# A change to a kernel

A Trainium2 kernel in raw Bass. Each change is traced through the code before it is run; then its result is given, and at the end why.

## The inputs

From the reference program:

~~~python
D_MODEL = 2048
BATCH = 1
SEQ = 256
DEPTH = 1
HEAD_DIM = 128
N_ATTN_HEADS = 8
ATTN_WIDTH = N_ATTN_HEADS * HEAD_DIM
CONV_CHANNELS = D_MODEL - ATTN_WIDTH
CONV_GROUPS = 8
MIX_WIDTH = ATTN_WIDTH + CONV_CHANNELS
IN_COLS = 3 * ATTN_WIDTH + 2 * CONV_CHANNELS
MOBA_BLOCK = 256
MOBA_TOPK = 3
Q_CHUNK = 64
CONV_WIDTH = 31
D_FF = 4 * D_MODEL
RMS_EPS = 1e-6
LN_EPS = 1e-5
DEPTH_2 = 2
GRID_W = 64
CTX_LEN = 256
HALF_DIM = HEAD_DIM // 2
AXIS_FREQS = HEAD_DIM // 4
ROPE_THETA = 10000.0
N_HEADS_A = 8
N_KV_A = 2
N_HEADS_B = 8
N_KV_B = 2
G_A = N_HEADS_A // N_KV_A
G_B = N_HEADS_B // N_KV_B
Q_BLOCK = 128
WINDOW = 128
BAND = Q_BLOCK + 2 * WINDOW
ATTN_SCALE = HEAD_DIM ** -0.5
NEG_INF = -1e30
Q_W = (N_HEADS_A + N_HEADS_B) * HEAD_DIM
KV_A_W = N_KV_A * HEAD_DIM
KV_B_W = N_KV_B * HEAD_DIM
KV_W = 2 * KV_A_W + 2 * KV_B_W
ATTN_WIDTH_2 = Q_W
EVEN_IN = Q_W + KV_W + ATTN_WIDTH_2
POOL_WIDTH = D_MODEL
POOL_SIZES = (2, 4, 8, 16)
N_POOL_GROUPS = len(POOL_SIZES)
EPS = 1e-6
def setup_inputs(seed=0):
    out = dict(first_inputs(seed))
    for name, value in second_inputs(seed + 1).items():
        if name != "x":
            out[name + "_2"] = value
    return out
def setup_inputs(seed=0):
    import zlib
    import numpy as np
    out = dict(_drawn_inputs(seed))
    spreads = {}
    factors = {'g_mix_pre': 2.945,
     'b_glu': 3.598,
     'ln_conv_g': 3.406,
     'ln_conv_b': 4.214,
     'g_mix_post': 3.649,
     'g_ffn_pre': 4.186,
     'g_ffn_post': 4.714,
     'ev_mod_b_2': 3.235,
     'ev_pre_g_2': 5.105,
     'ev_post_g_2': 22.478,
     'ev_q_norm_2': 8.0,
     'ev_k_norm_2': 8.0,
     'ev_sink_2': 8.0,
     'od_mod_b_2': 4.494,
     'od_pre_g_2': 4.745,
     'od_post_g_2': 23.053,
     'od_pool_scale_2': 3.255}
    for name, (base, spread) in spreads.items():
        noise = np.random.default_rng([zlib.crc32(name.encode()), seed]).standard_normal(out[name].shape)
        drawn = base * np.exp(spread * noise) if base else spread * noise
        out[name] = __import__('jax').numpy.asarray(drawn.astype(out[name].dtype))
    for name, factor in factors.items():
        out[name] = (out[name] * factor).astype(out[name].dtype)
    return out
~~~

## The kernel

This version passes the check below. Parts that the changes do not touch are left out, as marked.

~~~python
import math
from contextlib import ExitStack
import numpy as np
import concourse.bass as bass
import concourse.mybir as mybir
F32 = mybir.dt.float32
F32R = mybir.dt.float32r
ACT = mybir.ActivationFunctionType
ALU = mybir.AluOpType
AX = mybir.AxisListType
P = 128
T = 256
TT = T // P
D = 2048
KT = D // P
BW = 512
NBLK = D // BW
STEPS = 8
KPS = KT // STEPS
SLOTS = 4
FT = BW // P
# ... lines 22 to 26 left out
SCALE = HD ** -0.5
RMS_EPS = 1e-6
LN_EPS = 1e-5
POOL_PAD = 16
POOL_SIZES = (2, 4, 8, 16)
# ... lines 32 to 38 left out
BLOCK, ACC = {}, {}
_b = _a = 0
for _name, _nb, _na in PRODUCTS:
    BLOCK[_name], ACC[_name] = _b, _a
# ... lines 43 to 52 left out
MOD_VECTORS = dict(MOD_UNITS)
# ... lines 54 to 67 left out
_c = 0
for _name, _n in COLS:
# ... lines 70 to 76 stand in the diff
def build_program(nc, io, out):
    weights = {n: io[n].rearrange("(t p) n -> p t n", p=P)
               for n in ("w_in", "w_out", "w_ff1", "w_ff2", "ev_w_in", "ev_w_out", "od_w_in", "od_w_out", "od_pool_w")}
# ... lines 80 to 82 left out
    with ExitStack() as ctx:
        def sb(name, shape, dt=F32):
            return ctx.enter_context(nc.sbuf_tensor(name, shape, dt))
        def sem(name):
            return ctx.enter_context(nc.semaphore(name))
        raw = sb("raw", [P, 4, 4, BW])
# ... lines 89 to 93 left out
        a_hi, a_lo = a_pair[:, 0], a_pair[:, 1]
# ... lines 95 to 102 left out
        silu_c = sb("silu_c", [P, 2, KT])
        neg_sink = sb("neg_sink", [P, HEADS])
        mod_part = sb("mod_part", [P, 2, 2 * P // 4])
        quad = sb("quad", [P, P // 4])
        mod_cols = sb("mod_cols", [P, 8, KT])
        root_one = sb("root_one", [P, 1])
# ... lines 109 to 115 stand in the diff
        soft = sb("soft", [P, 2, 8])
        ln_rstd = sb("ln_rstd", [P, T])
        EV_GATE, EV_SHIFT, EV_SHIFT_C, EV_SCALE, EV_SCALE_C, OD_SHIFT, OD_SCALE, OD_GATE = range(8)
        banks = ctx.enter_context(nc.psum_tensor("banks", [P, 8, 512], F32))
        aux = banks[:, 4:8, :]
# ... lines 121 to 137 left out
        Y = view(R0, TT, D)
        X = view(R1, TT, D)
# ... lines 140 to 171 left out
        CTX_PAIRS = ((0, 1, 2, 3), (4, 5, 6, 7))
# ... lines 173 to 179 left out
        mod_tmp = view(R2 + 2048, 4, T)
# ... lines 181 to 186 left out
        def col(name, i, n=1):
            c = COL[name]
            return cols[:, bass.ds(c + i, n)] if not isinstance(i, int) else cols[:, c + i:c + i + n]
# ... lines 190 to 194 left out
        raw_in = [sem(f"raw_in{q}") for q in range(4)]
# ... lines 196 to 202 left out
        mod_summed = sem("mod_summed")
        mod_cols_ready = sem("mod_cols_ready")
# ... lines 205 to 210 stand in the diff
        grow_in = sem("grow_in")
        table_in = sem("table_in")
        h_out = sem("h_out")
        silu_ready = sem("silu_ready")
        dve_self = sem("dve_self")
        ssq_ready = sem("ssq_ready")
        var_ready = sem("var_ready")
        std_ready = sem("std_ready")
        h_ready = sem("h_ready")
        scale_ready = sem("scale_ready")
        tr_done = sem("tr_done")
        norm_hi = sem("norm_hi")
        norm_tmp = sem("norm_tmp")
        rstd_row = sem("rstd_row")
        rstd_ready = sem("rstd_ready")
        a_ready = sem("a_ready")
# ... lines 227 to 280 left out
        out_done = sem("out_done")
        def span(i, n):
# ... lines 283 to 289 stand in the diff
        def _(sp):
            def gate_to_dram(i, vector):
# ... lines 292 to 297 left out
            def load_block(b, w, row_tile, column, quarters=range(4)):
                for q in quarters:
                    sp.wait_ge(split_done, 8 * b + 2 * q + 2)
                    sp.dma_start(raw[:, q], w[:, row_tile(4 * q), column]).then_inc(raw_in[q], 16)
            def rows(first=0):
                return lambda k: slice(first + k, first + k + 4)
            sp.dma_start(X[:, 0, :], io["x"][0:P, :]).then_inc(x_first[0], 16)
            for n in range(2):
# ... lines 306 to 315 stand in the diff
                    sp.dma_start(qk_gain[:, 1, :], io["k_norm"].partition_broadcast(P)).then_inc(const_in, 16)
                    sp.dma_start(table[:, 0:512], io["dist_neg"]).then_inc(table_in, 16)
# ... lines 318 to 320 left out
            W = weights["w_out"]
            for u, (column, quarter) in enumerate(OUT_UNITS):
                sp.wait_ge(split_done, 8 * BLOCK["out"] + (2 * u + 2 if u < 4 else 8 + UNIT_ENDS[u - 4]))
                sp.dma_start(raw[:, u % 4], W[:, 4 * quarter:4 * quarter + 4, BW * column:BW * (column + 1)]
                             ).then_inc(raw_in[u % 4], 16)
# ... lines 326 to 443 left out
        @block.scalar
        def _(act):
# ... lines 446 to 452 stand in the diff
            def run_ahead(b):
                split_hi(b, range(4, 8))
                split_hi(b + 1, range(4))
# ... lines 456 to 460 left out
            def sums_of_squares(src, product, tiles=range(TT)):
                for tt in tiles:
                    nc.scalar.activation(product[:, tt, :], src[:, tt, :], ACT.Square, accum_out=norm_s[:, tt:tt + 1]).then_inc(ssq_ready, 1)
            def load_root():
                nc.scalar.activation(root_one[:], ones[:, 0:1], ACT.Sqrt)
            def root(n):
                act.wait_ge(var_ready, n + 1)
                nc.scalar.activation(norm_s[:, 4:6], norm_s[:, 2:4], ACT.Sqrt).then_inc(std_ready, 1)
            def norm_scaled(m, scale, hi, pairs):
                for j in pairs:
# ... lines 471 to 476 stand in the diff
                    for k in (2 * j, 2 * j + 1):
                        if j % 2:
# ... lines 479 to 490 stand in the diff
                act.wait_ge(a_ready, KT * 3 + (2 * j - 2 if j > 1 else 0))
                for k in (2 * j, 2 * j + 1):
                    nc.scalar.activation(mod_tmp[:, k % 4, :], norm_bank(3, k), ACT.Identity, bias=mod_cols[:, EV_SHIFT_C, k:k + 1],
                                         scale=mod_cols[:, EV_SCALE_C, k:k + 1]).then_inc(norm_tmp, 1)
                act.wait_ge(norm_tmp, NORM_TMP0[3] + 2 * j + 2)
                nc.scalar.activation(b_hi[:, 2 * j:2 * j + 2, :], mod_tmp[:, 2 * j % 4:2 * j % 4 + 2, :], ACT.Copy).then_inc(norm_hi, 2)
# ... lines 497 to 505 left out
            def residual_squares(columns):
                for c in columns:
                    for tt in range(TT):
                        act.wait_ge(h_ready, TT * c + tt + 1)
# ... lines 510 to 513 left out
            for n in range(2 * TT):
                tt, part = n // 2, slice(D // 2, D // 2 + BW) if n % 2 else slice(0, D // 2)
                act.wait_ge(x_first[max(n - 1, 0)], 16)
# ... lines 517 to 530 stand in the diff
                    split_hi(b, range(4, 8))
# ... lines 532 to 534 left out
                for f in range(FT):
                    e = nc.scalar.activation(sig[:, f, :], acc[0][:, T * f:T * (f + 1)], ACT.Sigmoid,
                                             bias=col("b_glu", 8 + 4 * i + f))
# ... lines 538 to 540 left out
            def qkv_read(n):
                half, part = n // 3, n % 3
                block_done(QKV + n)
                a2 = acc[n % 2][:, :]
                if part < 2:
                    e = nc.scalar.activation(qk_T[:, HEADS * part + FT * half:HEADS * part + FT * (half + 1), :],
                                             a2.rearrange("p (f t) -> p f t", f=FT), ACT.Copy)
                else:
                    e = nc.scalar.activation(v_tok1[:, :, BW * half:BW * (half + 1)], a2.rearrange("p (t n) -> p t n", t=TT), ACT.Copy)
                e.then_inc(acc_free, 1)
# ... lines 551 to 553 left out
            def ahead1(steps):
                for f in steps:
                    if not 24 <= f < 56:
                        split_hi(QKV + 3 + f // STEPS, [f % STEPS])
                        continue
                    unit, half = OUT_STEPS[f - 24]
                    act.wait_ge(step_done, 8 * BLOCK["out"] + f - 24 + 1)
                    act.wait_ge(raw_in[unit % 4], 16 * (BLOCK["out"] + unit // 4 + 1))
                    nc.scalar.activation(w_hi[:, f % SLOTS], raw[:, unit % 4, KPS * half:KPS * half + KPS, :],
                                         ACT.Copy).then_inc(hi_ready, 1)
# ... lines 564 to 570 left out
            def head_slot1(m):
# ... lines 572 to 575 left out
                if m < HEADS:
                    act.wait_ge(neg_max, m + 1)
                    for tt in range(TT):
                        e = nc.scalar.activation(prob1[:, p, tt, :], score1[p][:, T * tt:T * (tt + 1)], ACT.Exp,
                                                 bias=soft[:, p, 2 + tt:3 + tt], scale=SCALE, accum_out=soft[:, p, 4 + tt:5 + tt])
                    e.then_inc(exp_done, 1)
                    act.wait_ge(inv_ready, m + 1)
                    for tt in range(TT):
                        nc.scalar.activation(prob1[:, p, tt, :], prob1[:, p, tt, :], ACT.Copy,
                                             scale=soft[:, p, tt:tt + 1]).then_inc(prob_ready, 1)
# ... lines 586 to 594 stand in the diff
                head_slot1(m)
            ahead1([32])
# ... lines 597 to 606 left out
            for k in range(CONV_TILES + 1):
                if k < CONV_TILES:
                    nc.scalar.activation(conv_sq[:, k, :], conv_y[:, k, :], ACT.Silu, bias=col("ln_b", k),
                                         scale=col("ln_g", k)).then_inc(conv_sq_ready, 1)
# ... lines 611 to 676 left out
            for n in range(NBLK):
# ... lines 678 to 683 left out
                for tt in range(TT):
# ... lines 685 to 689 left out
                    if n == NBLK - 1:
                        act.wait_ge(ff_squared, TT * n + tt + 1)
# ... lines 692 to 701 stand in the diff
                pair_modulated(m, scale, shift, a_hi, [5, 6])
                split_hi(block, [6])
                pair_modulated(m, scale, shift, a_hi, [7])
                split_hi(block, [7])
            first_pairs(2, b + 1, mod_cols[:, EV_SCALE, :], mod_cols[:, EV_SHIFT, :])
            def q_block(b, par, n):
                block_done(b)
                nc.scalar.activation(q_sb[n % 2], acc[par][:, :], ACT.Copy).then_inc(acc_free, 1)
# ... lines 710 to 730 left out
            for n in range(3):
                b = BLOCK["evq"] + n
                pairs = CTX_PAIRS[n] if n < 2 else ()
# ... lines 734 to 828 left out
            for n in range(4):
# ... lines 830 to 847 left out
                row_block("evo", n, (n + 1) % 2)
# ... lines 849 to 856 stand in the diff
                nc.scalar.activation(b_hi[:, FT * g:FT * (g + 1), :], pooled, ACT.Copy).then_inc(u_hi, 1)
# ... lines 858 to 907 left out
        def _(dve):
            chain = [0]
            def link(ins):
                chain[0] += 1
                ins.then_inc(dve_self, 1)
                dve.wait_ge(dve_self, chain[0])
            def split_lo(b, steps):
                for s in steps:
                    dve.wait_ge(hi_ready, 8 * b + s + 1)
                    nc.vector.tensor_tensor(w_lo[:, s % SLOTS], raw[:, s // 2, KPS * (s % 2):KPS * (s % 2) + KPS, :],
                                            w_hi[:, s % SLOTS].bitcast(F32), ALU.subtract).then_inc(split_done, 1)
            def run_ahead(b, between=None):
                for m in range(4):
                    split_lo(b + (m >= 2), (4, 5) if m == 0 else (6, 7) if m == 1 else (0, 1) if m == 2 else (2, 3))
                    if between:
                        between(m)
# ... lines 924 to 947 left out
            def halves(unit, h0, n):
                for h in range(h0, h0 + n):
                    mod_step(unit, h // 2, h % 2)
            def three(unit, kt0):
                return lambda m: halves(unit, 2 * kt0 + (0, 2, 3, 5)[m], (2, 1, 2, 1)[m])
            def each(unit, h0, counts):
                return lambda m: halves(unit, h0 + sum(counts[:m]), counts[m])
# ... lines 955 to 972 left out
            ff_temp = [table[:], table[:]]
# ... lines 974 to 979 left out
            def mean_eps(n, total, result, meanwhile=None):
                nc.vector.tensor_scalar(norm_s[:, 2:4], total, 1.0 / D, RMS_EPS, ALU.mult, ALU.add).then_inc(var_ready, 1)
                if meanwhile:
                    meanwhile()
                dve.wait_ge(std_ready, n + 1)
                link(nc.vector.reciprocal(result, norm_s[:, 4:6]))
            def token_diagonals():
                for tt in range(TT):
                    nc.vector.tensor_scalar(token_diag[:, tt, :], ident[:], norm_s[:, 6 + tt:7 + tt], None,
# ... lines 989 to 996 stand in the diff
                for j in pairs:
                    tmp = mod_tmp[:, 2 * j % 4:2 * j % 4 + 2, :]
                    dve.wait_ge(norm_hi, KT * m + 2 * j + 2)
                    if j % 2:
                        if j > 1:
                            dve.wait_ge(a_ready, KT * m + 2 * j - 2)
                        for k in range(2):
                            n = 2 * j + k
                            e = nc.vector.tensor_scalar(tmp[:, k, :], norm_bank(m, n), scale[:, n:n + 1], shift[:, n:n + 1],
                                                        ALU.mult, ALU.add)
# ... lines 1007 to 1017 stand in the diff
                add_to_residual([3])
                pairs(2)
# ... lines 1020 to 1034 left out
            dve.sem_inc(head_out, 2)
            for tt in range(TT):
                part = slice(D // 2 + BW, D)
# ... lines 1038 to 1041 left out
            dve.wait_ge(ssq_ready, 2 * TT)
            link(nc.vector.tensor_reduce(norm_s[:, 0:2], ssq_part[:, :, 0:3], AX.X, ALU.add))
# ... lines 1044 to 1060 stand in the diff
                    pair, t, c = o // (2 * TAPS), o % (2 * TAPS) // 2, o % 2
                    ct = 2 * pair + c
                    src, y, w = conv_in[:, ct, t:t + T], conv_y[:, ct, :], col("w_dw", TAPS * ct + t)
                    if t == 0:
                        e = nc.vector.tensor_scalar(y, src, w, col("b_dw", ct), ALU.mult, ALU.add)
                    else:
                        dve.wait_ge(conv_tap, o - 1)
                        e = nc.vector.scalar_tensor_tensor(y, src, w, y, ALU.mult, ALU.add)
                    e.then_inc(conv_tap, 1)
                tap_now[0] += n
            for i in range(2):
# ... lines 1072 to 1083 stand in the diff
                    e = nc.vector.scalar_tensor_tensor(conv_in[:, FT * i + f, PAD:HPAD], acc[1][:, T * f:T * (f + 1)],
                                                       col("b_glu", FT * i + f), sig[:, f, :], ALU.add, ALU.mult)
# ... lines 1086 to 1091 left out
            def ahead1(f):
                if not 24 <= f < 56:
                    split_lo(QKV + 3 + f // STEPS, [f % STEPS])
                    return
                unit, half = OUT_STEPS[f - 24]
                dve.wait_ge(hi_ready, 8 * BLOCK["out"] + f - 24 + 1)
                nc.vector.tensor_tensor(w_lo[:, f % SLOTS], raw[:, unit % 4, KPS * half:KPS * half + KPS, :],
                                        w_hi[:, f % SLOTS].bitcast(F32), ALU.subtract).then_inc(split_done, 1)
# ... lines 1100 to 1112 left out
            def head_slot1(m):
# ... lines 1114 to 1116 left out
                if m < HEADS:
                    dve.wait_ge(exp_done, m + 1)
                    nc.vector.reciprocal(soft[:, p, 0:2], soft[:, p, 4:6]).then_inc(inv_ready, 1)
                if m < HEADS - 1:
                    softmax1(m + 1)
# ... lines 1122 to 1128 stand in the diff
                    if m < 7:
                        conv_taps((CONV_TILES * TAPS - tap_now[0]) // (7 - m))
# ... lines 1131 to 1136 left out
            nc.vector.tensor_scalar(ln_rstd[:], ln_mean, 1.0 / 1024, None, ALU.mult).then_inc(ln_centre, 1)
            dve.wait_ge(ln_centre, 1)
            nc.vector.tensor_tensor(conv_y, conv_y, ln_rstd[:].unsqueeze(1).to_broadcast([P, CONV_TILES, T]),
                                    ALU.subtract).then_inc(ln_centre, 1)
# ... lines 1141 to 1151 stand in the diff
            dve.wait_ge(conv_sq_ready, 2)
            link(nc.vector.reciprocal(ln_rstd[:], ln_rstd[:]))
            nc.vector.tensor_tensor(conv_y, conv_y, ln_rstd[:].unsqueeze(1).to_broadcast([P, CONV_TILES, T]),
                                    ALU.mult).then_inc(ln_act, 1)
            ahead1(36)
            for k in range(CONV_TILES):
                dve.wait_ge(conv_hi, k + 1)
                nc.vector.tensor_tensor(b_lo[:, HEADS + k, :], conv_sq[:, k, :], b_hi[:, HEADS + k, :].bitcast(F32),
                                        ALU.subtract).then_inc(conv_ready, 1)
                if k in (0, 2, 5):
                    ahead1({0: 37, 2: 38, 5: 39}[k])
            def gained(squares, i, source, each_tile=None, tiles=range(TT)):
                for tt in tiles:
                    dve.wait_ge(y_squared, squares + tt + 1)
# ... lines 1166 to 1171 left out
            dve.wait_ge(grow_in, 16)
            for i in range(3):
# ... lines 1174 to 1185 stand in the diff
                for c in columns:
                    for tt in range(TT):
# ... lines 1188 to 1193 stand in the diff
            xy_count = [0]
            def gained_products(i, tiles=range(TT)):
                for tt in tiles:
                    part = slice(BW * i, BW * (i + 1))
                    xy_count[0] += 1
                    if xy_count[0] > TT:
# ... lines 1200 to 1217 stand in the diff
            gain = col("g_ffn_pre", 0, KT)
            add_to_residual(range(2))
# ... lines 1220 to 1223 left out
            split_lo(BLOCK["ff"], [3])
            add_to_residual([3])
# ... lines 1226 to 1232 stand in the diff
            split_lo(BLOCK["ff"], [5])
            norm_scaled(1, gain, a_hi, a_lo, range(6, 8))
            split_lo(BLOCK["ff"], (6, 7))
            def spread(p, start, end, total, hidden=1, outer=1):
                weight = lambda places: sum(hidden if q // 8 % 8 < 4 else outer for q in places)
                done = lambda q: total * weight(range(start, q)) // weight(range(start, end))
                return done(p), done(p + 1) - done(p)
            def ff_mods(n):
                def turn(unit, part, sums_before, temp, p, start):
                    first, count = spread(p, start, start + 5 * MOD_VECTORS[unit], 4 * MOD_VECTORS[unit])
                    if count:
# ... lines 1244 to 1264 stand in the diff
                                                col("ev_post_g", 0, KT), ALU.mult).then_inc(gate_cols, 1)
                    if p == 132:
# ... lines 1267 to 1314 left out
            def last_add(n, tiles=range(TT)):
                for tt in tiles:
# ... lines 1317 to 1320 left out
                    part = ff_sum[:, tt, BW * n:BW * (n + 1)]
                    nc.vector.tensor_tensor(part, part, outer_acc(FF_GROUPS - 1, n)[:, BW * tt:BW * (tt + 1)],
                                            ALU.add).then_inc(ff_tile, 1)
            def ff_gained(n, tiles=range(TT)):
                for tt in tiles:
                    dve.wait_ge(ff_squared, TT * n + tt + 1)
                    part = ff_sum[:, tt, BW * n:BW * (n + 1)]
# ... lines 1328 to 1332 left out
            for n in range(NBLK):
                each_ahead(BLOCK["ff"] + 28 + n, ff_beside(FF_GROUPS - 1, 4 + n), 8 if n < NBLK - 1 else 6)
                if n < NBLK - 1:
                    last_add(n)
                    dve.wait_ge(ff_tile, TT * (n + 1))
                    dve.sem_inc(acc_free, 1)
# ... lines 1339 to 1344 left out
            last_add(NBLK - 1, [1])
            dve.wait_ge(ff_tile, TT * NBLK)
# ... lines 1347 to 1353 stand in the diff
                dve.wait_ge(q_sq, m + 1)
                link(nc.vector.tensor_reduce(head_s[:, 0:8], rope_t[0].rearrange("p (h d) -> p h d", h=8), AX.X, ALU.add))
                nc.vector.tensor_scalar(head_s[:, 0:8], head_s[:, 0:8], 1.0 / HD, RMS_EPS, ALU.mult, ALU.add).then_inc(head_var, 1)
# ... lines 1357 to 1377 left out
            for n in range(3):
                b = BLOCK["evq"] + n
                pairs = CTX_PAIRS[n] if n < 2 else ()
# ... lines 1381 to 1477 left out
            for n in range(4):
# ... lines 1479 to 1481 left out
                if n < NBLK - 1:
                    gained(2 * (NBLK + n), n, acc[(n + 1) % 2], gained_tile)
                    dve.wait_ge(gained_tile, TT * (NBLK + n + 1))
                    dve.sem_inc(acc_free, 1)
# ... lines 1486 to 1488 left out
                gained_products(NBLK - 1, [tt])
            last_tile(0)
# ... lines 1491 to 1497 stand in the diff
            nc.vector.memset(u_pad, 0.0).then_inc(u_zero, 1)
            def pool_windows(g):
                size = POOL_SIZES[g]
                bufs = (win_a, win_b)
                def add(level):
                    w, out_of = 2 ** (level + 1), 8 - 2 ** level
                    lo, hi = POOL_PAD - out_of, POOL_PAD + T + out_of
# ... lines 1505 to 1511 left out
                def part(m):
# ... lines 1513 to 1521 left out
                    if m == 2:
                        mean = bufs[(levels - 1) % 2][:, :, POOL_PAD:POOL_PAD + T]
                        link(nc.vector.tensor_tensor(mean, mean, inv_cnt[:, g, :].unsqueeze(1).to_broadcast([P, FT, T]), ALU.mult))
                        nc.vector.tensor_tensor(pooled, mean, u_pad[:, :, POOL_PAD:POOL_PAD + T], ALU.subtract).then_inc(u_pooled, 1)
                    if m == 3:
                        dve.wait_ge(u_hi, g + 1)
                        nc.vector.tensor_tensor(b_lo[:, FT * g:FT * (g + 1), :], pooled, b_hi[:, FT * g:FT * (g + 1), :].bitcast(F32),
                                                ALU.subtract).then_inc(u_ready, 1)
                return part
            def gate_sum(n):
# ... lines 1532 to 1538 stand in the diff
                    if windows:
                        windows(m)
                    if n > 4 and m == 0:
                        gate_sum(n - 5)
                    each("od_gate", 10 + sum(sum(c) for c in gate_steps[:n]), gate_steps[n])(m)
# ... lines 1544 to 1551 stand in the diff
            b = BLOCK["pool"]
            for g in range(4):
                if g == 0:
                    gate_sum(3)
                if g == 3:
                    mod_out(4, [(OD_GATE, col("od_mod_b", 2 * KT, KT))])
                    nc.vector.tensor_tensor(mod_cols[:, OD_GATE, :], mod_cols[:, OD_GATE, :], col("od_post_g", 0, KT),
                                            ALU.mult).then_inc(gate_cols, 1)
# ... lines 1560 to 1584 left out
        def _(pe):
# ... lines 1586 to 1642 left out
            def product(b, a, out, form, hi, lo, ready=None, per=1, base=0, beside=None, by_tile=False):
                pe.wait_ge(acc_free, a + 1)
                for s in range(STEPS):
# ... lines 1646 to 1651 left out
                    if ready is not None:
                        pe.wait_ge(ready, base + (KPS * s + KPS - 1) // per + 1)
                    pe.wait_ge(split_done, 8 * b + s + 9)
                    form(b, s, out, hi, lo).then_inc(step_done, 1)
                    if beside:
                        beside(s)
            def transposes(m, src, groups=range(KT // 2)):
# ... lines 1659 to 1673 stand in the diff
                            tile = src[:, tt, P * (2 * j + k):P * (2 * j + k + 1)]
# ... lines 1675 to 1678 left out
                    e.then_inc(tr_done, 1)
# ... lines 1680 to 1682 left out
            def norm_product(m, b, a, form, lead):
                keep_warm(WARM[m])
                transposes(m, X, range(lead))
                pe.wait_ge(acc_free, a + 1)
                for s in range(STEPS):
                    pe.wait_ge(a_ready, KT * m + KPS * s + KPS)
                    pe.wait_ge(split_done, 8 * b + s + 9)
                    (wide_step(b, s, a_pair, wide_acc[0]) if form is wide_step
# ... lines 1691 to 1696 stand in the diff
                            e = nc.tensor.matmul(aux[:, 0, P * tt:P * (tt + 1)], ones[:], token_diag[:, tt, :], start=True, stop=True)
                        e.then_inc(rstd_row, 1)
            def sum_mod(unit, vectors, u):
# ... lines 1700 to 1703 left out
                for v in range(vectors):
                    parts = mod_part[:, v, :].rearrange("p (k c) -> p c k", c=4)
                    for c in range(4):
                        e = nc.tensor.matmul(aux[32 * c:32 * (c + 1), 3, KT * v:KT * (v + 1)], quad[:], parts[:, c, :],
                                             start=True, stop=True)
# ... lines 1709 to 1715 stand in the diff
            for n in range(1, 4):
                product(BLOCK["u"] + n, ACC["u"] + n, acc[n % 2], step_feature, a_hi, a_lo)
            def qkv_step(n, s):
# ... lines 1719 to 1723 left out
                form(b, s, acc[n % 2][:, :], a_hi, a_lo).then_inc(step_done, 1)
# ... lines 1725 to 1844 left out
            for n in range(4):
                def ctx_beside(s):
                    if n < 3 and s in (1, 3, 5, 6):
                        transposes(3, Y, [CTX_PAIRS[n - 1][(s + 1) // 2 - 1 if s < 6 else 3]])
                if n:
# ... lines 1850 to 1856 stand in the diff
                x_acc, ctx_acc = kv_acc[m]
                pe.wait_ge(acc_free, ACC["evkv"] + 1 + m)
                for s in range(STEPS):
# ... lines 1860 to 1863 left out
                    step_tokens(b, s, ctx_acc, b_hi, b_lo).then_inc(step_done, 1)
# ... lines 1865 to 1919 left out
            for n in range(4):
                product(BLOCK["evo"] + n, ACC["evo"] + n, acc[(n + 1) % 2], step_tokens, b_hi, b_lo, z_ready, FT, 0,
                        by_tile=n == 3)
# ... lines 1923 to 1929 stand in the diff
                for par in range(2):
# ... lines 1931 to 1944 left out
def shape_constants():
# ... lines 1946 to 1956 left out
    count = [np.clip(pos + w // 2, 0, T) - np.clip(pos - w // 2, 0, T) for w in POOL_SIZES]
# ... lines 1958 to 1967 left out
def kernel(**inputs):
# ... lines 1969 to 1996 left out
    io = {n[3:]: nc.dram_tensor(n, v.shape, mybir.dt.from_np(v.dtype), kind="ExternalInput").ap() for n, v in arrays.items()}
# ... lines 1998 to 2001 left out
~~~

## The check

Each version is built for the chip and then run in the instruction-level simulator with its race detector on. The run must end, and the outputs must be finite and agree with the reference within bounds. A version can fail by a data race, a semaphore race, a deadlock, NaN or inf, wrong values, a read of memory that it has not written, or a refusal by the build. The simulator fills memory that was never written with NaN and refuses most reads of bytes that still belong to an earlier tile. The race detector takes semaphore waits and drains, with what follows from them, as order. Queue order serves between TensorE's matmuls and transposes, except in the row-tile case below; on another engine it does not order a compute instruction's write after an earlier compute instruction's read, whatever the distance. It also counts as data races, when nothing orders them, two engines on one PSUM bank and 32-partition quadrant, reads included; two matmuls from different row tiles of one tiling mode into one bank and quadrant; and two Pool instructions in which different Q7 cores both read or both write the same 16 partitions, the cores being counted from each operand's start partition. A wait on an engine's compute instruction covers its earlier compute instructions. Most reads of SBUF or PSUM bytes last written under another tensor's name are refused, padding included.

## Change 1, to the kernel above

~~~diff
--- before.py
+++ after.py
@@ -70,7 +70,7 @@
     COL[_name] = _c
     _c += _n
 NCOLS = _c
-NORM_TMP0 = {2: 0, 3: KT // 2, 4: KT // 2 + KT}
+NORM_TMP0 = {2: 0, 3: KT // 2 - 2, 4: KT // 2 - 2 + KT}
 R0, R1, R2, R3, SCRATCH = 0, 4096, 8192, 10240, 11264
 HPAD = T + PAD
 UPAD = T + 2 * POOL_PAD
@@ -109,7 +109,7 @@
         ssq_part = sb("ssq_part", [P, TT, NBLK])
         yy_part = sb("yy_part", [P, TT, NBLK])
         xy_part = sb("xy_part", [P, TT, NBLK])
-        sums = sb("sums", [P, 4, TT])
+        sums = sb("sums", [P, 5, TT])
         resid_s = sb("resid_s", [P, TT])
         norm_s = sb("norm_s", [P, 8])
         head_s = sb("head_s", [P, 16])
@@ -205,6 +205,9 @@
         const_in = sem("const_in")
         ident_in = sem("ident_in")
         cols_in = sem("cols_in")
+        raw_first = sem("raw_first")
+        head_cols = sem("head_cols")
+        pair_tmp = sem("pair_tmp")
         x_first = [sem(f"x_first{i}") for i in range(3)]
         tile_done = sem("tile_done")
         x_in = sem("x_in")
@@ -283,7 +286,7 @@
             return slice(i, i + n) if isinstance(i, int) else bass.ds(i, n)
         def norm_bank(m, k):
             j = k // 2
-            return aux[:, 2 + j % 2 if m == 3 else j % 4, T * (k % 2):T * (k % 2) + T]
+            return aux[:, 2 + j % 2 if m == 3 else 3 if k == 1 else j % 4, T * (k % 2):T * (k % 2) + T]
         block = ctx.enter_context(nc.Block())
         HEAD1, HEAD2 = 0, HEADS
         @block.sync
@@ -306,10 +309,12 @@
                 half = slice(D // 2 * n, D // 2 * (n + 1))
                 sp.dma_start(X[:, 1, half], io["x"][P:2 * P, half]).then_inc(x_first[1 + n], 16)
             sp.dma_start(ident[:], io["ident"]).then_inc(ident_in, 16)
+            W = weights["w_in"]
+            sp.dma_start(raw[:, 0, 0:KPS], W[:, 0:KPS, 4096:4096 + BW]).then_inc(raw_first, 16)
             sp.dma_start(cols[:], io["cols"]).then_inc(cols_in, 16)
-            W = weights["w_in"]
+            sp.dma_start(raw[:, 0, KPS:2 * KPS], W[:, KPS:2 * KPS, 4096:4096 + BW]).then_inc(raw_in[0], 16)
             for n, c0 in enumerate((4096, 3072, 4096 + BW, 3072 + BW)):
-                load_block(BLOCK["u"] + n, W, rows(), slice(c0, c0 + BW))
+                load_block(BLOCK["u"] + n, W, rows(), slice(c0, c0 + BW), range(0 if n else 1, 4))
                 if n == 0:
                     sp.dma_start(quad[:], io["quad"]).then_inc(const_in, 16)
                     sp.dma_start(qk_gain[:, 0, :], io["q_norm"].partition_broadcast(P)).then_inc(const_in, 16)
@@ -446,7 +451,7 @@
             def split_hi(b, steps):
                 for s in steps:
                     act.wait_ge(step_done, 8 * b + s + 1)
-                    if s % 2 == 0:
+                    if s % 2 == 0 and (s or not isinstance(b, int) or b):
                         act.wait_ge(raw_in[s // 2], 16 * (b + 1))
                     nc.scalar.activation(w_hi[:, s % SLOTS], raw[:, s // 2, KPS * (s % 2):KPS * (s % 2) + KPS, :],
                                          ACT.Copy).then_inc(hi_ready, 1)
@@ -471,6 +476,14 @@
                     act.wait_ge(tr_done, KT // 2 * m + j + 1)
                     for k in (2 * j, 2 * j + 1):
                         nc.scalar.activation(hi[:, k, :], norm_bank(m, k), ACT.Copy, scale=scale[:, k:k + 1]).then_inc(norm_hi, 1)
+            def first_column(m, scale, shift, hi):
+                act.wait_ge(tr_done, KT // 2 * m + 1)
+                if m > 2:
+                    act.wait_ge(a_ready, KT * m)
+                nc.scalar.activation(mod_tmp[:, 0, :], norm_bank(m, 0), ACT.Identity, bias=shift[:, 0:1],
+                                     scale=scale[:, 0:1]).then_inc(pair_tmp, 1)
+                act.wait_ge(pair_tmp, m // 2)
+                nc.scalar.activation(hi[:, 0, :], mod_tmp[:, 0, :], ACT.Copy).then_inc(norm_hi, 1)
             def pair_modulated(m, scale, shift, hi, pairs):
                 for j in pairs:
                     act.wait_ge(tr_done, KT // 2 * m + j + 1)
@@ -479,12 +492,11 @@
                             nc.scalar.activation(hi[:, k, :], norm_bank(m, k), ACT.Identity, bias=shift[:, k:k + 1],
                                                  scale=scale[:, k:k + 1]).then_inc(norm_hi, 1)
                         else:
-                            if m > 2 or k > 3:
-                                act.wait_ge(a_ready, KT * m + 2 * j - 2)
+                            act.wait_ge(a_ready, KT * m + 2 * j - 2)
                             nc.scalar.activation(mod_tmp[:, k % 4, :], norm_bank(m, k), ACT.Identity, bias=shift[:, k:k + 1],
                                                  scale=scale[:, k:k + 1]).then_inc(norm_tmp, 1)
                     if j % 2 == 0:
-                        act.wait_ge(norm_tmp, NORM_TMP0[m] + j + 2)
+                        act.wait_ge(norm_tmp, NORM_TMP0[m] + j)
                         nc.scalar.activation(hi[:, 2 * j:2 * j + 2, :], mod_tmp[:, 2 * j % 4:2 * j % 4 + 2, :], ACT.Copy).then_inc(norm_hi, 2)
             def ctx_pair(j):
                 act.wait_ge(tr_done, KT // 2 * 3 + j + 1)
@@ -517,14 +529,18 @@
                 nc.scalar.activation(Y[:, tt, part], X[:, tt, part], ACT.Square,
                                      accum_out=ssq_part[:, tt, n % 2:n % 2 + 1]).then_inc(ssq_ready, 1)
             root(0)
+            act.wait_ge(raw_first, 16)
+            split_hi(0, [0])
             act.wait_ge(cols_in, 16)
             gain = col("g_mix_pre", 0, KT)
-            split_hi(0, [0])
             for j in range(KT // 2):
                 norm_scaled(0, gain, a_hi, [j])
                 if j:
+                    if j == 1:
+                        act.wait_ge(raw_in[0], 16)
                     split_hi(0, [j])
-            nc.scalar.activation(silu_c[:].rearrange("p a k -> p (a k)"), col("c", 0, 2 * KT), ACT.Silu).then_inc(silu_ready, 1)
+                if j == 4:
+                    nc.scalar.activation(silu_c[:].rearrange("p a k -> p (a k)"), col("c", 0, 2 * KT), ACT.Silu).then_inc(silu_ready, 1)
             for i in range(2):
                 b = BLOCK["u"] + 2 * i
                 if i:
@@ -586,9 +602,10 @@
                 if m >= 2:
                     head_read1(m - 2)
                 if m < 4:
-                    ahead1(range(6 * m + 4, 6 * m + 10))
-                    if m:
-                        qkv_read(2 + m)
+                    for k in range(6):
+                        ahead1([6 * m + 4 + k])
+                        if m and k == 2 * m - 1:
+                            qkv_read(2 + m)
                 elif m < HEADS:
                     ahead1([24 + m])
             for m in range(HEADS):
@@ -692,10 +709,12 @@
                         if tt == TT - 1:
                             root(3)
                         gained_squares(0, n, [tt])
-            split_hi(b + 1, (2, 3))
+            split_hi(b + 1, [2])
             root(4)
+            split_hi(b + 1, [3])
             def first_pairs(m, block, scale, shift):
-                pair_modulated(m, scale, shift, a_hi, range(4))
+                first_column(m, scale, shift, a_hi)
+                pair_modulated(m, scale, shift, a_hi, range(1, 4))
                 split_hi(block, [4])
                 pair_modulated(m, scale, shift, a_hi, [4])
                 split_hi(block, [5])
@@ -849,8 +868,9 @@
                 if n:
                     act.wait_ge(y_squared, TT * (NBLK + n + 1))
                     gained_squares(1, n - 1)
-            split_hi(b + 1, (2, 3))
+            split_hi(b + 1, [2])
             root(7)
+            split_hi(b + 1, [3])
             first_pairs(4, b + 1, mod_cols[:, OD_SCALE, :], mod_cols[:, OD_SHIFT, :])
             def u_round(g):
                 act.wait_ge(u_pooled, g + 1)
@@ -989,8 +1009,8 @@
                                             ALU.mult).then_inc(scale_ready, 1)
             def norm_scaled(m, scale, hi, lo, pairs):
                 for j in pairs:
-                    dve.wait_ge(norm_hi, KT * m + 2 * j + 2)
                     for k in (2 * j, 2 * j + 1):
+                        dve.wait_ge(norm_hi, KT * m + (k + 1 if j == 0 else 2 * j + 2))
                         nc.vector.scalar_tensor_tensor(lo[:, k, :], norm_bank(m, k), scale[:, k:k + 1],
                                                        hi[:, k, :].bitcast(F32), ALU.mult, ALU.subtract).then_inc(a_ready, 1)
             def pair_modulated(m, scale, shift, hi, lo, pairs):
@@ -1007,11 +1027,18 @@
                         link(e)
                     nc.vector.tensor_tensor(lo[:, 2 * j:2 * j + 2, :], tmp, hi[:, 2 * j:2 * j + 2, :].bitcast(F32),
                                             ALU.subtract).then_inc(a_ready, 2)
+            def first_pair(m, scale, shift, hi, lo):
+                dve.wait_ge(tr_done, KT // 2 * m + 1)
+                link(nc.vector.tensor_scalar(mod_tmp[:, 1, :], norm_bank(m, 1), scale[:, 1:2], shift[:, 1:2], ALU.mult, ALU.add))
+                nc.vector.tensor_copy(hi[:, 1, :], mod_tmp[:, 1, :]).then_inc(norm_hi, 1)
+                dve.wait_ge(norm_hi, KT * m + 2)
+                nc.vector.tensor_tensor(lo[:, 0:2, :], mod_tmp[:, 0:2, :], hi[:, 0:2, :].bitcast(F32), ALU.subtract).then_inc(a_ready, 2)
             def first_pairs(m, block, scale, shift):
                 def pairs(*js):
                     pair_modulated(m, scale, shift, a_hi, a_lo, js)
+                head_residual(1)
+                first_pair(m, scale, shift, a_hi, a_lo)
                 add_to_residual([1])
-                pairs(0)
                 add_to_residual([2])
                 pairs(1)
                 split_lo(block, [2])
@@ -1044,17 +1071,20 @@
             dve.wait_ge(ident_in, 16)
             mean_eps(0, norm_s[:, 0:2], norm_s[:, 6:8])
             token_diagonals()
+            split_lo(0, [0])
             dve.wait_ge(cols_in, 16)
             gain = col("g_mix_pre", 0, KT)
-            split_lo(0, [0])
             for j in range(KT // 2):
                 norm_scaled(0, gain, a_hi, a_lo, [j])
                 if j:
                     split_lo(0, [j])
+                if j in (5, 7):
+                    if j == 5:
+                        dve.wait_ge(silu_ready, 1)
+                    halves("ev_gate", (j - 5) // 2, 1)
             dve.wait_ge(const_in, 48)
             nc.vector.tensor_scalar(neg_sink[:], col("sink", 0, HEADS), -1.0, None, ALU.mult)
             link(nc.vector.memset(conv_in[:, :, 0:PAD], 0.0))
-            dve.wait_ge(silu_ready, 1)
             tap_now = [0]
             def conv_taps(n):
                 for o in range(tap_now[0], min(tap_now[0] + n, CONV_TILES * TAPS)):
@@ -1072,12 +1102,12 @@
                 b = BLOCK["u"] + 2 * i
                 if i == 0:
                     split_lo(b + 1, (0, 1))
-                    halves("ev_gate", 0, 2)
+                    halves("ev_gate", 2, 1)
                     split_lo(b + 1, (2, 3))
-                    halves("ev_gate", 2, 2)
+                    halves("ev_gate", 3, 1)
                 else:
                     run_ahead(b, lambda m: conv_taps(7 + m % 2))
-                run_ahead(b + 1, each("ev_gate", 4, (2, 2, 2, 2)) if i == 0 else lambda m: conv_taps(7 + m % 2))
+                run_ahead(b + 1, each("ev_gate", 4, (1, 1, 1, 1)) if i == 0 else lambda m: conv_taps(7 + m % 2))
                 block_done(b + 1)
                 dve.wait_ge(acc_free, 2 + ACC["u"] + 2 * i + 1)
                 for f in range(FT):
@@ -1122,7 +1152,7 @@
                 if m < 4:
                     for k in range(6):
                         ahead1(6 * m + k + 4)
-                        conv_taps(4 if k else 3)
+                        conv_taps(3 if k == 0 or m == 3 else 4)
                         if k == 2 and m >= 2:
                             head_low1(m - 2)
                 else:
@@ -1141,11 +1171,11 @@
             ahead1(31)
             ahead1(32)
             head_low1(HEADS - 2)
-            halves("ev_gate", 12, 1)
+            halves("ev_gate", 8, 1)
             ahead1(33)
             head_low1(HEADS - 1)
             ahead1(34)
-            halves("ev_gate", 13, 2)
+            halves("ev_gate", 9, 2)
             ahead1(35)
             dve.wait_ge(ln_sum, 2)
             nc.vector.tensor_scalar(ln_rstd[:], ln_var, 1.0 / 1024, LN_EPS, ALU.mult, ALU.add).then_inc(ln_act, 1)
@@ -1174,12 +1204,12 @@
                 for f in range(40 + 4 * i, 44 + 4 * i):
                     ahead1(f)
                     if f % 2:
-                        halves("ev_gate", 15 + 2 * i + f % 4 // 2, 1)
+                        halves("ev_gate", 11 + 2 * i + f % 4 // 2, 1)
                 gained(2 * i, i, out_acc[i])
             for f in range(52, 58):
                 ahead1(f)
                 if f < 56:
-                    halves("ev_gate", 21 + f - 52, 1)
+                    halves("ev_gate", 17 + f - 52, 1)
             gained(6, 3, out_acc[3], None, [0])
             dve.wait_ge(y_squared, TT * NBLK)
             def add_to_residual(columns=range(NBLK)):
@@ -1188,6 +1218,12 @@
                         part = slice(BW * c, BW * (c + 1))
                         nc.vector.scalar_tensor_tensor(X[:, tt, part], Y[:, tt, part], resid_s[:, tt:tt + 1], X[:, tt, part],
                                                        ALU.mult, ALU.add).then_inc(h_ready, 1)
+            def head_residual(second):
+                for tt in range(TT):
+                    part = slice(T * second, T * (second + 1))
+                    e = nc.vector.scalar_tensor_tensor(X[:, tt, part], Y[:, tt, part], resid_s[:, tt:tt + 1], X[:, tt, part],
+                                                       ALU.mult, ALU.add)
+                    e.then_inc(h_ready if second else head_cols, 1)
             def post_scale(n, meanwhile=None):
                 link(nc.vector.tensor_reduce(norm_s[:, 0:2], ssq_part[:], AX.X, ALU.add))
                 mean_eps(n, norm_s[:, 0:2], resid_s[:], meanwhile)
@@ -1200,18 +1236,24 @@
                         dve.wait_ge(xy_done, xy_count[0] - TT)
                     nc.vector.scalar_tensor_tensor(xy_junk[:, tt, :], Y[:, tt, part], 1.0, X[:, tt, part], ALU.mult, ALU.mult,
                                                    accum_out=xy_part[:, tt, i:i + 1]).then_inc(xy_done, 1)
-            def residual_sums(n, squares, meanwhile):
+            def residual_sums(n, squares):
                 dve.wait_ge(yy_done, squares)
                 dve.wait_ge(xy_done, squares)
-                xx, yy, xy, t = (sums[:, i, :] for i in range(4))
+                xx, yy, xy, t, base = (sums[:, i, :] for i in range(5))
                 nc.vector.tensor_reduce(yy, yy_part[:], AX.X, ALU.add)
                 link(nc.vector.tensor_reduce(xy, xy_part[:], AX.X, ALU.add))
                 link(nc.vector.tensor_tensor(t, yy, resid_s[:], ALU.mult))
                 link(nc.vector.scalar_tensor_tensor(t, xy, 2.0, t, ALU.mult, ALU.add))
                 link(nc.vector.tensor_tensor(t, t, resid_s[:], ALU.mult))
+                nc.vector.scalar_tensor_tensor(norm_s[:, 2:4], t, 1.0 / D, base, ALU.mult, ALU.add).then_inc(var_ready, 1)
+                head_residual(0)
+                dve.wait_ge(std_ready, n + 1)
+                link(nc.vector.reciprocal(norm_s[:, 6:8], norm_s[:, 4:6]))
+                token_diagonals()
                 link(nc.vector.tensor_tensor(xx, xx, t, ALU.add))
-                mean_eps(n, xx, norm_s[:, 6:8], meanwhile)
-                token_diagonals()
+                residual_base()
+            def residual_base():
+                link(nc.vector.tensor_scalar(sums[:, 4, :], sums[:, 0, :], 1.0 / D, RMS_EPS, ALU.mult, ALU.add))
             post_scale(1, lambda: gained(6, 3, out_acc[3], None, [1]))
             dve.wait_ge(x_in, 16)
             dve.wait_ge(acc_free, 2 + ACC["ff"])
@@ -1226,7 +1268,7 @@
             norm_scaled(1, gain, a_hi, a_lo, [2, 3])
             dve.wait_ge(ssq_ready, 2 * TT + 8)
             link(nc.vector.tensor_reduce(sums[:, 0, :], ssq_part[:], AX.X, ALU.add))
-            mean_eps(2, sums[:, 0, :], norm_s[:, 6:8])
+            mean_eps(2, sums[:, 0, :], norm_s[:, 6:8], residual_base)
             token_diagonals()
             split_lo(BLOCK["ff"], [4])
             norm_scaled(1, gain, a_hi, a_lo, range(4, 6))
@@ -1244,21 +1286,21 @@
                         turn_parts(unit, first // 4, part + first // 4, sums_before, temp, first % 4, count)
                 def go(i):
                     p = 8 * n + i
-                    if 6 <= p < 17:
-                        first, count = spread(p, 6, 17, 7)
-                        halves("ev_gate", 25 + first, count)
-                    elif 17 <= p < 22:
-                        turn("ev_gate", 0, 0, ff_temp, p, 17)
-                    elif 22 <= p < 102:
-                        halves("ev_shift", *spread(p, 22, 102, 32, 3, 4))
-                    elif 102 <= p < 112:
-                        turn("ev_shift", 0, 1, ff_temp, p, 102)
-                    elif 112 <= p < 192:
-                        halves("ev_scale", *spread(p, 112, 192, 32, 3, 4))
-                    elif 192 <= p < 202:
-                        turn("ev_scale", 0, 2, ff_temp, p, 192)
-                    elif 204 <= p < 244:
-                        halves("od_shift", *spread(p, 204, 244, 16))
+                    if 6 <= p < 28:
+                        first, count = spread(p, 6, 28, 11)
+                        halves("ev_gate", 21 + first, count)
+                    elif 28 <= p < 33:
+                        turn("ev_gate", 0, 0, ff_temp, p, 28)
+                    elif 33 <= p < 111:
+                        halves("ev_shift", *spread(p, 33, 111, 32, 3, 4))
+                    elif 111 <= p < 121:
+                        turn("ev_shift", 0, 1, ff_temp, p, 111)
+                    elif 121 <= p < 199:
+                        halves("ev_scale", *spread(p, 121, 199, 32, 3, 4))
+                    elif 199 <= p < 209:
+                        turn("ev_scale", 0, 2, ff_temp, p, 199)
+                    elif 209 <= p < 246:
+                        halves("od_shift", *spread(p, 209, 246, 16))
                     if p == 68:
                         mod_out(0, [(EV_GATE, col("ev_mod_b", 32, KT))])
                         nc.vector.tensor_tensor(mod_cols[:, EV_GATE, :], mod_cols[:, EV_GATE, :],
@@ -1347,7 +1389,7 @@
             dve.sem_inc(acc_free, 1)
             dve.wait_ge(ff_squared, TT * NBLK)
             post_scale(3, lambda: last_tile(1))
-            residual_sums(4, TT * NBLK, lambda: add_to_residual([0]))
+            residual_sums(4, TT * NBLK)
             first_pairs(2, BLOCK["evq"], mod_cols[:, EV_SCALE, :], mod_cols[:, EV_SHIFT, :])
             dve.wait_ge(table_in, 32)
             def head_norm(m, src, gain):
@@ -1491,7 +1533,7 @@
             dve.wait_ge(y_squared, 2 * TT * NBLK)
             post_scale(6, lambda: last_tile(1))
             dve.sem_inc(acc_free, 1)
-            residual_sums(7, 2 * TT * NBLK, lambda: add_to_residual([0]))
+            residual_sums(7, 2 * TT * NBLK)
             first_pairs(4, BLOCK["odu"], mod_cols[:, OD_SCALE, :], mod_cols[:, OD_SHIFT, :])
             dve.wait_ge(table_in, 48)
             dve.wait_ge(a_ready, 5 * KT)
@@ -1532,7 +1574,7 @@
                 dve.wait_ge(low_out, 4 * FF_GROUPS + 4 + n + 1)
                 g4 = silu_g[:, FT * n:FT * (n + 1), :]
                 nc.vector.tensor_tensor(g4, wide_high[n % 2], g4, ALU.add).then_inc(acc_free, 1)
-            gate_steps = [(1, 1, 1, 0)] * 2 + [(1, 0, 1, 0)] * 2 + [(0, 0, 0, 0)] + [(1, 1, 1, 1)] * 2 + [(2, 2, 0, 0)]
+            gate_steps = [(1, 0, 1, 0), (1, 1, 1, 0), (1, 0, 1, 0), (1, 0, 1, 0), (0, 0, 0, 1), (1, 1, 1, 1), (1, 1, 1, 1), (2, 2, 0, 0)]
             for n in range(8):
                 windows = pool_windows(n - 1) if 1 <= n <= 4 else None
                 def beside(m):
@@ -1544,8 +1586,8 @@
                     if n == 7 and m == 2:
                         mod_turn("od_gate", 0, 0, 4, raw_temp)
                 if n == 0:
-                    split_lo(BLOCK["odu"] + 1, range(4))
                     for m in range(4):
+                        split_lo(BLOCK["odu"] + 1, [m])
                         beside(m)
                 else:
                     run_ahead(BLOCK["odu"] + n, beside)
@@ -1659,15 +1701,17 @@
                 if m != 1:
                     pe.wait_ge(scale_ready, TT * (m + 1))
                 for j in groups:
-                    if m in (1, 2, 4):
+                    if m in (2, 4) and j == 0:
+                        pe.wait_ge(head_cols, TT * m // 2)
+                    elif m in (1, 2, 4):
                         pe.wait_ge(h_ready, TT * NBLK * {1: 0, 2: 1, 4: 2}[m] + TT * (j // 2 + 1))
                     if m == 3:
                         if j > 1:
                             pe.wait_ge(norm_tmp, NORM_TMP0[3] + 2 * j - 2)
                         else:
                             pe.wait_ge(a_ready, 3 * KT)
-                    elif j > 3:
-                        pe.wait_ge(a_ready, KT * m + 2 * j - 6)
+                    elif j > 2:
+                        pe.wait_ge(a_ready, KT * m + max(2 * j - 6, 2))
                     for k in range(2):
                         for tt in range(TT):
                             o = norm_bank(m, 2 * j + k)[:, P * tt:P * (tt + 1)]
@@ -1691,6 +1735,8 @@
                      else form(b, s, acc[0][:, :], a_hi, a_lo)).then_inc(step_done, 1)
                     if s + lead < KT // 2:
                         transposes(m, X, [s + lead])
+                    if m == 0 and s == STEPS - 1:
+                        pe.wait_ge(ident_in, 16)
                     if m == 1 and s == 5:
                         pe.wait_ge(scale_ready, 2 * TT)
                         for tt in range(TT):
@@ -1709,7 +1755,6 @@
                 e.then_inc(mod_summed, 1)
             pe.sem_inc(step_done, SLOTS)
             pe.sem_inc(pv_done, 2)
-            pe.wait_ge(ident_in, 16)
             pe.wait_ge(ones_ready, 1)
             pe.wait_ge(x_first[0], 16)
             norm_product(0, BLOCK["u"], ACC["u"], step_feature, 3)
@@ -1850,7 +1895,7 @@
                     product(BLOCK["evq"] + n, ACC["evq"] + n, acc[n % 2], step_tokens, a_hi, a_lo, beside=ctx_beside)
                     q_transposes(n - 1, q_tiles)
                 else:
-                    norm_product(2, BLOCK["evq"], ACC["evq"], step_tokens, 4)
+                    norm_product(2, BLOCK["evq"], ACC["evq"], step_tokens, 3)
             pe.wait_ge(a_ready, 4 * KT)
             for m in range(2):
                 b = BLOCK["evkv"] + m
@@ -1923,7 +1968,7 @@
                 if n == 1:
                     sum_mod("od_scale", 2, 3)
             pe.wait_ge(mod_cols_ready, 4)
-            norm_product(4, BLOCK["odu"], ACC["odu"], wide_step, 4)
+            norm_product(4, BLOCK["odu"], ACC["odu"], wide_step, 3)
             for g in range(1, 4):
                 wide_product(BLOCK["odu"] + g, ACC["odu"] + g, g % 2)
             with pe.Fori(0, 2) as i:
~~~

### Trace

1. Hunks in diff order.
- `NORM_TMP0` drops by 2 for m=3 and m=4.
- `sums` gains a fifth row; semaphores `raw_first`, `head_cols`, `pair_tmp` are new.
- `norm_bank` puts column k=1 in aux bank 3 (except m=3).
- Sync: the first quarter of block 0 loads in two halves.
- ACT `split_hi` skips its `raw_in` wait at b=0, s=0; new `first_column`; `pair_modulated` always waits `a_ready` for even j; `silu_c` moves to j=4.
- ACT: `qkv_read` is interleaved; `root(4)` and `root(7)` go before the split of step 3; `first_pairs` begins with `first_column`.
- DVE: `norm_scaled` waits per column for j=0; new `first_pair`, `head_residual`, `residual_base`; `residual_sums` is reshaped.
- DVE: `ev_gate` halves are renumbered; conv taps, `ff_mods` places, `gate_steps` and the splits at n=0 change.
- PE: `head_cols` wait for j=0, `a_ready` wait from j=3, `ident_in` wait moved late, lead 3 for m=2 and m=4.

2. Split load. `raw[:, 0, 0:KPS]` raises `raw_first`, `raw[:, 0, KPS:2*KPS]` raises `raw_in[0]` by 16. Step 0 follows `act.wait_ge(raw_first, 16)`; step 1 follows `act.wait_ge(raw_in[0], 16)` at j=1. `load_block` covers quarters 1 to 3, so `raw_in[0]` reaches 16 for block 0 and 32 for block 1. This agrees with `16 * (b + 1)`.

3. Bank 3. Can column 1 be overwritten by k=7, which shares bank 3 columns 256..511? Transposes for j=3 now wait `KT * m + max(0, 2)`, which is both columns of pair 0. j=4 waits 2 and reuses bank 0; j=5 waits 4. With k=0 in bank 0 and k=1 in bank 3, DVE may read column 0 while ACT reads column 1. The earlier mod sums in aux bank 3 are read by DVE ahead of the residual adds that PE waits on, except where the readers are left out. Nothing printed conflicts.

4. The `ident_in` move. For m=0, transposes wait `scale_ready` of 2, and DVE writes `token_diag` after its own `dve.wait_ge(ident_in, 16)`. The new PE wait comes at step 7 of block u. `keep_warm` is left out; the later users of `ident` come after the wait.

5. Residual counts. `head_residual(0)` adds 2 to `head_cols`, so PE waits 2 at m=2 and 4 at m=4. `head_residual(1)` adds 2 to `h_ready`, and columns 1 to 3 add 6, so each norm still adds 8. PE j=1 at m=2 waits 8 + 2 = 10, which is `head_residual(1)`, writer of X[256:512]. The X reads of `gained_products` are covered by `xy_done`.

6. Sums. `base` = xx/D + eps is written by `residual_base` under `link`, first inside `mean_eps(2, ...)`, and again after xx is updated. The variance is t/D + base, the same value as before. `sums` has five rows for it. `norm_s[:, 2:4]` is rewritten after `std_ready` of the previous root. Closed.

7. `norm_tmp`. Even pairs 2, 4, 6 add 6 at m=2, and the eight pairs of `ctx_pair` add 16 at m=3, so the bases are 0, 6 and 22, and j=2 waits base+2. This agrees with `NORM_TMP0[m] + j`. `pair_tmp` is waited at m//2 = 1, then 2: right.

8. `norm_hi` in the new first pair. ACT `first_column` ends `nc.scalar.activation(hi[:, 0, :], ...).then_inc(norm_hi, 1)`. DVE does `nc.vector.tensor_copy(hi[:, 1, :], mod_tmp[:, 1, :]).then_inc(norm_hi, 1)`, then `dve.wait_ge(norm_hi, KT * m + 2)`, then reads `hi[:, 0:2, :]`. At m=2 the semaphore starts at 32 and the wait is for 34. Intended: 33 from ACT column 0 and 34 from DVE column 1, in either order.

9. Can another increment supply the 34? After `first_column`, ACT enters `pair_modulated` with j=1. It waits `tr_done` 8*2 + 2 = 18, then, since j is odd, runs `activation(hi[:, 2, :], ...)` with `norm_hi` +1 at once and the same for k=3. The changed `a_ready` wait sits only in the `else` branch, for even j. So 34 can be ACT column 0 plus ACT column 2.

10. Does something hold `tr_done` 18 back until the DVE copy is done? PE for j=1 waits `h_ready` 10, raised by `head_residual(1)`, which DVE issues before `first_pair`. It also waits `scale_ready` 6, raised earlier still, and the `a_ready` wait starts at j=3. PE therefore transposes pair 1 with no tie to the copy. The ACT waits are on `tr_done` and its own `pair_tmp`; none names a result of the copy.

11. Does DVE queue order save the read of `hi[:, 1]`? The Trainium skill's Vector page says that the DRAIN does not make a same-engine read after write safe. The only wait between the copy and the subtract is this one, and ACT alone can meet it. The `link` before the copy covers only the `tensor_scalar`. The wait can thus be met by different increments, and the read of column 1 is left unordered. The same occurs at m=4: base 64, wait 66, ACT columns 0 and 2.

12. Later waits on `norm_hi`. Pair 1 waits KT*m+4: columns 0 to 3 give exactly 4, and ACT's j=2 increment needs `a_ready` KT*m+2, which comes after the subtract. That wait is unambiguous. In `norm_scaled` for m=0 and m=1 only ACT raises `norm_hi`, so k+1 names one increment.

13. Remaining counts. `ev_gate`: the halves start at 0, 1, 2, 3, 4..7, 8, 9..10, 11..16, 17..20, 21..31, totalling 32. `gate_steps` sums 2+3+2+2+1+4+4+4 = 22, as before. Lead 3: step s waits a pair whose transposes were issued; ACT's split 4 needs step 0, which needs pair 0 only. No cycle in the printed lines. The DMA side of the mods is left out.

14. Weighing. The bank, sum and load changes close. The fault met first is `dve.wait_ge(norm_hi, KT * m + 2)` at m=2: two engines raise the semaphore without order, and ACT's column 2 can stand in for DVE's column 1. The ambiguity is there on every schedule, while the stale read of `hi[:, 1]` is only its possible consequence. The forecast is a semaphore race, with the data race on `a_hi` second.

Verdict before the run: it fails with a semaphore race (chance of passing: 10 in 100).

### Result

The version failed with a semaphore race.

~~~text
SemaphoreRace: Activation (I-2499) increments semaphore 136:norm_hi from 34 to 35 and is not ordered after DVE (I-5803)'s wait for it >= 34, which can be met by DVE (I-5802) (incremented it to 33) and also by this update: on hardware the wait may pass after either.
~~~

## Trying a fix

Steps 8 to 11 found this: the wait for `norm_hi` >= 34 at m=2 needs DVE's copy and ACT column 0, but ACT column 2, here 34 to 35, can replace the copy's increment. ACT must raise the count alone, and the copy needs its own wait; m=4 shares both lines.

~~~diff
--- before.py
+++ after.py
@@ -484,5 +484,5 @@
                                      scale=scale[:, 0:1]).then_inc(pair_tmp, 1)
                 act.wait_ge(pair_tmp, m // 2)
-                nc.scalar.activation(hi[:, 0, :], mod_tmp[:, 0, :], ACT.Copy).then_inc(norm_hi, 1)
+                nc.scalar.activation(hi[:, 0, :], mod_tmp[:, 0, :], ACT.Copy).then_inc(norm_hi, 2)
             def pair_modulated(m, scale, shift, hi, pairs):
                 for j in pairs:
@@ -1031,5 +1031,5 @@
                 dve.wait_ge(tr_done, KT // 2 * m + 1)
                 link(nc.vector.tensor_scalar(mod_tmp[:, 1, :], norm_bank(m, 1), scale[:, 1:2], shift[:, 1:2], ALU.mult, ALU.add))
-                nc.vector.tensor_copy(hi[:, 1, :], mod_tmp[:, 1, :]).then_inc(norm_hi, 1)
+                link(nc.vector.tensor_copy(hi[:, 1, :], mod_tmp[:, 1, :]))
                 dve.wait_ge(norm_hi, KT * m + 2)
                 nc.vector.tensor_tensor(lo[:, 0:2, :], mod_tmp[:, 0:2, :], hi[:, 0:2, :].bitcast(F32), ALU.subtract).then_inc(a_ready, 2)
~~~

ACT column 0 alone now takes `norm_hi` from 32 to 34, or from 64 to 66, and `link` orders the copy before the subtract. Each norm still adds 16, so later thresholds keep their meaning, and `a_ready` still follows both columns. No cycle is added, because `link` waits only on DVE's copy. The remaining risk is a second fault behind this one, in bank 3 or in left-out users of `mod_tmp`, `a_hi` and the changed mod schedule. Chance of passing: 77 in 100.

The patched version passed the check.

The pass, in the simulator and not on a chip, confirms that the two lines together close the race for `norm_hi`. It tests neither hunk alone. The patch cures the fault: ACT makes the pair's count, and `link` supplies the order that the subtract needs, so nothing of the change is given up. "ACT must raise the count alone, and the copy needs its own wait" is too strict: with both increments of 1 kept, a wait of ACT for `a_ready` >= `KT * m + 2` before column 2 would put that increment after DVE's wait, and would serve too. That was not run.

## Why change 1 failed

The message rests on this rule: an update that could stand in for the one a wait is meant for must be ordered after that wait, or after the updates that the wait counted. Before the change ACT alone raised `norm_hi` for pair 0, at m=2 and m=4 by one increment of 2 on the copy of both columns, so a count named its writers.

A chip could be harmed. The unordered subtract could read stale values of `hi[:, 1]` and spoil `lo`. The failing version was not run on a chip.

The trace in hindsight. The trace forecast the right failure. Steps 9 and 10 decided it, and both hold. Step 3 on the earlier readers of aux bank 3, step 4 on `keep_warm` and step 13 on the DMA side of the mods rested on left-out lines. The patched version passes with the bank, sum, load and count changes untouched, which settles those doubts for the check. The second fault named, the unordered read of `a_hi` column 1, was never reported by a run; in the patched version `link` orders that read.

To carry over. When a change splits a pair of increments on one semaphore between two engines, check whether one engine's next increment can reach the waited value without the other's, and whether that wait was also the only order for a same-engine read after write.
